# A change to a kernel

A Trainium2 kernel in raw Bass. Each change is traced through the code before it is run; then its result is given, and at the end why.

## The inputs

From the reference program:

~~~python
D_MODEL = 1024
BATCH = 1
SEQ = 512
DEPTH = 1
DEC_BATCH = 8
DEC_SEQ = 4
PAST_LEN = 2048
PAGE_SIZE = 128
HEAD_DIM = 64
N_HEADS_A = 12
N_HEADS_B = 4
N_HEADS = N_HEADS_A + N_HEADS_B
WIDTH_A = N_HEADS_A * HEAD_DIM
WIDTH_B = N_HEADS_B * HEAD_DIM
DIL_PATTERNS = ((128, 1), (512, 4), (2048, 16))
MAX_WINDOW = 2048
BAND_BLOCK = 128
N_IDX_HEADS = 8
IDX_DIM = 64
TOPK_MAX = 256
Q_BLOCK = 128
N_BUCKETS = 32
REL_MAX_DIST = 2048
D_FF = 2816
D_PLE = 256
PROJ_SIZES = (WIDTH_A, WIDTH_A, WIDTH_A, WIDTH_B, HEAD_DIM, HEAD_DIM, N_IDX_HEADS * IDX_DIM, IDX_DIM, N_IDX_HEADS)
D_PROJ = sum(PROJ_SIZES)
B_ROW = 2 * HEAD_DIM + IDX_DIM
ALPHA = (2 * DEPTH) ** 0.25
BETA = (8 * DEPTH) ** -0.25
LN_EPS = 1e-5
kernel_name = "hymba_dilated_dsa_macaron_decoder_step"
_row_gather = jax.vmap(lambda a, i: a[i])
_drawn_inputs = setup_inputs
def setup_inputs(seed: int = 0) -> dict:
    key = jax.random.key(seed)
    ks = jax.random.split(key, 24)
    n_pages = PAST_LEN // PAGE_SIZE
    n_used = DEC_BATCH * n_pages
    n_pool = n_used + max(1, n_used // 4)
    w_buf = min(MAX_WINDOW, PAST_LEN)
    nrm = lambda k, shape, scale: jax.random.normal(k, shape, jnp.float32) * scale
    page_table = jax.random.permutation(ks[6], n_pool)[:n_used].reshape(DEC_BATCH, n_pages).astype(jnp.int32)
    return {
        "x_prompt": nrm(ks[0], (BATCH, SEQ, D_MODEL), 1.0),
        "x_sample": nrm(ks[1], (DEC_BATCH, DEC_SEQ, D_MODEL), 1.0),
        "cache_a_kv": nrm(ks[2], (DEPTH, DEC_BATCH, w_buf, 2, N_HEADS_A, HEAD_DIM), 1.0),
        "cache_b": nrm(ks[3], (DEPTH, n_pool, PAGE_SIZE, B_ROW), 1.0),
        "page_table": page_table,
        "p_prompt": nrm(ks[4], (DEPTH, BATCH, SEQ, D_PLE), 1.0),
        "p_sample": nrm(ks[5], (DEPTH, DEC_BATCH, DEC_SEQ, D_PLE), 1.0),
        "ln_g": 1.0 + nrm(ks[7], (DEPTH, 3, D_MODEL), 0.02),
        "ln_b": nrm(ks[8], (DEPTH, 3, D_MODEL), 0.02),
        "ffn1_wi": nrm(ks[9], (DEPTH, D_MODEL, 2 * D_FF), D_MODEL ** -0.5),
        "ffn1_wo": nrm(ks[10], (DEPTH, D_FF, D_MODEL), BETA * D_FF ** -0.5),
        "w_in": nrm(ks[11], (DEPTH, D_MODEL, D_PROJ), D_MODEL ** -0.5),
        "kidx_ln_g": 1.0 + nrm(ks[12], (DEPTH, IDX_DIM), 0.02),
        "kidx_ln_b": nrm(ks[13], (DEPTH, IDX_DIM), 0.02),
        "w_out": nrm(ks[14], (DEPTH, D_MODEL, D_MODEL), BETA * D_MODEL ** -0.5),
        "ffn2_wi": nrm(ks[15], (DEPTH, D_MODEL, 2 * D_FF), D_MODEL ** -0.5),
        "ffn2_wo": nrm(ks[16], (DEPTH, D_FF, D_MODEL), BETA * D_FF ** -0.5),
        "ple_proj": nrm(ks[17], (DEPTH, D_PLE, D_MODEL), D_PLE ** -0.5),
        "ple_gate": nrm(ks[18], (DEPTH, D_MODEL, D_MODEL), D_MODEL ** -0.5),
        "rel_bias": nrm(ks[19], (N_BUCKETS, N_HEADS), 0.5),
    }
def setup_inputs(seed=0):
    import zlib
    import numpy as np
    out = dict(_drawn_inputs(seed))
    spreads = {}
    factors = {}
    for name, (base, spread) in spreads.items():
        noise = np.random.default_rng([zlib.crc32(name.encode()), seed]).standard_normal(out[name].shape)
        drawn = base * np.exp(spread * noise) if base else spread * noise
        out[name] = __import__('jax').numpy.asarray(drawn.astype(out[name].dtype))
    for name, factor in factors.items():
        out[name] = (out[name] * factor).astype(out[name].dtype)
    return out
~~~

## The kernel

This version passes the check below. Parts that the changes do not touch are left out, as marked.

~~~python
from contextlib import ExitStack
from math import log
import concourse.bass as bass
import numpy as np
from concourse import mybir
F32 = mybir.dt.float32
F32R = mybir.dt.float32r
I32 = mybir.dt.int32
ACT = mybir.ActivationFunctionType
ALU = mybir.AluOpType
AX = mybir.AxisListType
D_MODEL, SEQ, DEC_BATCH, DEC_SEQ, PAST, PAGE = 1024, 512, 8, 4, 2048, 128
HD, HEADS_A, HEADS_B, IDX_HEADS = 64, 12, 4, 8
D_FF, D_PLE, BUCKETS, REL_MAX = 2816, 256, 32, 2048
ROW_B = 3 * HD
WIDTH_A = HEADS_A * HD
# ... lines 17 to 19 left out
TOPK_PROMPT, TOPK_DEC = 128, 256
IDX_SCALE = HD ** -0.5 * IDX_HEADS ** -0.5
NEG = -1.0e30
TAKEN = -3.0e38
TAKEN_LIMIT = -2.0e38
NDEC = DEC_BATCH * DEC_SEQ
T = SEQ + NDEC
# ... lines 27 to 32 left out
QB_BLOCKS = SEQ // 128
PAGES = PAST // PAGE
C_QI, C_IDX, C_KV, C_KA, C_VA, C_QA, C_QB, N_PROJ = 0, 4, 5, 6, 12, 18, 24, 26
# ... lines 36 to 47 left out
STAGE_TILES = {name: tiles for name, _, tiles in STAGES}
# ... lines 49 to 68 left out
def build_program(nc, x_t, p_t, cache_a, cache_b, page_table, ln, kidx_g, kidx_b, w, rel_bias,
                  rel_rows, consts, onehots, patterns, mask_new, toeplitz, y_t, kv_a_t, a_sample, kv_b_t, ki_b):
    ctx = ExitStack()
    with ctx:
# ... lines 73 to 92 left out
        CP = sb("consts_sb", [128, 352])
        BIAS_A = sb("bias_a", [128, KEYS_A])
        BIAS_N = sb("bias_a_new", [128, 4, NDEC])
# ... lines 96 to 100 left out
        SMALL = sb("small", [128, 96])
        e_at = place["at"]
        IDENT = CP[:, 0:128]
# ... lines 104 to 119 left out
        MNEW = sb("mask_new_sb", [128, 4, NDEC], at=h_at + 24576)
# ... lines 121 to 126 left out
        PROJ = sb("proj", [128, N_PROJ, T], at=h_at)
        vp_at = h_at + N_PROJ * T * 4
        VP = sb("v_prompt", [128, QB_BLOCKS, WIDTH_A], at=vp_at)
        wk_at = vp_at + QB_BLOCKS * WIDTH_A * 4
        TOE = sb("bias_toeplitz", [128, 2, SEQ], at=wk_at)
        PTS = sb("probs_t", [128, 2, SEQ], at=wk_at + 10240)
        MSK = sb("topk_work", [128, 3, SEQ], at=wk_at + 14336)
        TM = sb("bias_masked", [128, 2, SEQ], at=wk_at + 20480)
        KIT = sb("kidx_t", [128, T], at=wk_at + 24576)
        assert wk_at + 24576 + T * 4 <= h_end
        LP = [sb(f"logits{i}", [128, SEQ], at=wk_at + 4096 + 2048 * i if i < 3 else wk_at + 24576) for i in range(4)]
        KI0 = sb("kidx_wi_tok", [128, 5, 72], at=wk_at + 20480)
        KIN = sb("kidx_norm", [128, 5, 128], at=wk_at + 20480 + 1440)
        RL = sb("idx_relu", [128, 2, SEQ], at=wk_at + 10240)
        KIPT = sb("kidx_pages_t", [128, 2, 4, 128], at=wk_at + 4096)
        RLD = sb("idx_relu_dec", [128, 2, 2, 128], at=wk_at + 8192)
        KNEW = sb("k_a_new_tok", [NDEC, WIDTH_A], at=y_at)
        VNEW = sb("v_a_new_tok", [NDEC, WIDTH_A], at=y_at + 3072)
# ... lines 145 to 150 left out
        SC = sb("idx_scores", [NDEC, PAST + NDEC], at=e_at)
# ... lines 152 to 159 left out
        VBT = sb("kv_b_tok", [128, QB_BLOCKS, 128], at=split_at + 18432)
        VBN = sb("kv_b_new_tok", [NDEC, 128], at=split_at + 20480)
# ... lines 162 to 165 left out
        KNT = sb("k_a_new_t", [128, 6, NDEC], at=raw_at + 10112)
# ... lines 167 to 169 left out
        STA = sb("logits_a", [128, 4, ALL_A], at=h_at + 65536)
        STB = sb("logits_b", [128, PAST + NDEC], at=h_at + 65536 + 14848)
        OA = sb("out_a", [128, WIDTH_A], at=h_at + 65536 + 23168)
        OB = sb("out_b", [128, 128], at=h_at + 65536 + 26240)
        VN2 = sb("v_a_new", [NDEC, WIDTH_A], at=h_at + 65536 + 26752)
        assert h_at + 65536 + 26752 + 3072 <= h_end
        SM_MINS, SM_MIN, SM_DEN, SM_BMAX, SM_BSUM = 64, 76, 80, 84, 90
        BANK = [ctx.enter_context(nc.psum_tensor(f"bank{i}", [128, 512], F32)) for i in range(8)]
        REV_DRAM = nc.dram_tensor("rev_bias", [16, 128, 640], F32, kind="Internal").ap()
        names = """setup_in ids_in ln_in ones_done relt_done tables_ps rev_in rev_out
# ... lines 180 to 183 left out
            proj_a proj_d kiw_ps ki_var ki_std kin_done kit_ps kit_sb kb2_done tr_ps tr_a tr_d qblocks_done
            ix_ps ix_relu ix_acc wsel_ps wsel_done kp_t kp_sb kp_sc kp_relu kp_sum kp_row ix_causal
            topk_prompt_done sc_ps logits_done exp_done den_done probs_done pt_ps pt_sb pv_done o_sb tm_done
            new_rows_out proj_out copy_done
            oh_in kv_b_new_in q_free vnew_in
            ka_t ka_sb ka_sc ka_logits expa_done
            topk_dec_done kc_ready kc_ready_d kb_t kb_sb kb_sc b_logits b_max b_exp b_den
            pt_ps2 pt_a pt_d vb_all ob_sb oa_sb ob_t va_used va_pair ot_done o_tail o_tail_rest
            oh_ready o_ready dve_step""".split()
        S = {n: ctx.enter_context(nc.semaphore(n)) for n in names}
        raw_loaded = [ctx.enter_context(nc.semaphore(f"raw_loaded{i}")) for i in range(RAW_SLOTS)]
        toe_in = [ctx.enter_context(nc.semaphore(f"toe_in{i}")) for i in range(2)]
        ar_in = [ctx.enter_context(nc.semaphore(f"ar_in{i}")) for i in range(4)]
        pg_in = [ctx.enter_context(nc.semaphore(f"pg_in{i}")) for i in range(4)]
        kv_in = [ctx.enter_context(nc.semaphore(f"kv_in{i}")) for i in range(8)]
        x_in = [ctx.enter_context(nc.semaphore(f"x_in{i}")) for i in range(2)]
        y_out = [ctx.enter_context(nc.semaphore(f"y_out{i}")) for i in range(2)]
        block = ctx.enter_context(nc.Block())
        UP_ITERS = KF // 2
        SCORE_BANK = [BANK[0], BANK[1], BANK[6], BANK[7]]
        N_STEPS = 4 * (HEADS_A + HEADS_B)
        def raw_slot(u0, j):
            return (u0 + j) % RAW_SLOTS
# ... lines 207 to 224 stand in the diff
        PT_DONE_D = [(9 + 2 * a) // 2 for a in range(3)]
        def pt_group(i):
            if 2 <= i < 7:
                return "b", i - 2, 0
            j = i if i < 2 else i - 5
            return "a", j // 2, j % 2
        def pt_copies(i):
            which, q, part = pt_group(i)
            bank = BANK[5 + i % 2]
            if which == "b":
                if q == 4:
                    return [(PTB[0:32, 16, :], bank[0:32, 0:128])]
                return [(PTB[:, 4 * q:4 * q + 4, :].rearrange("p g n -> p (g n)"), bank[:, :])]
            if part == 0:
                return [(PTA[:, q % 2, 0:4, :].rearrange("p g n -> p (g n)"), bank[:, :])]
            return [(PTA[:, q % 2, 4:7, :].rearrange("p g n -> p (g n)"), bank[:, 0:384]),
                    (PTA[0:32, q % 2, 7, :], bank[0:32, 384:512])]
        def load_kv_page(eng, q):
            g, b = q // DEC_BATCH, q % DEC_BATCH
            page = eng.value_load(PAGE_IDS[0:1, b * PAGES + g:b * PAGES + g + 1], min_val=0, max_val=cache_b.shape[0] - 1)
# ... lines 245 to 247 left out
        def _(sp):
# ... lines 249 to 261 left out
            def load_stage(name, first, iters, copies=0, copy0=0):
                with sp.Fori(first, iters) as i:
# ... lines 264 to 301 left out
            for c in range(N_PROJ):
# ... lines 303 to 305 left out
                elif 11 <= c < 7 + PAGES:
# ... lines 307 to 310 left out
                elif 8 <= c < 11:
                    cache_copy(28 + c)
            sp.dma_start(ki_b, KIN[:, :, 0:HD]).then_inc(S["proj_out"], 16)
            sp.wait_ge(S["proj_a"], N_PROJ)
            sp.wait_ge(S["proj_d"], N_PROJ)
            sp.dma_start(kv_a_t.rearrange("c p n -> p c n"), PROJ[:, C_KA:C_KA + 12, 0:SEQ]).then_inc(S["proj_out"], 16)
            sp.dma_start(kv_b_t, PROJ[:, C_KV, :]).then_inc(S["proj_out"], 16)
            def load_rows(n, kv, b, k):
# ... lines 319 to 324 left out
                if k < STRIDED_BLOCKS:
                    src = cache_a[b, 512 * k:512 * k + 512, cols].rearrange("(j r) n -> j r n", r=16)[:, 0:4, :]
                else:
                    r0 = PAST - 512 + 128 * (k - STRIDED_BLOCKS)
                    src = cache_a[b, r0:r0 + 128, cols]
                sp.dma_start(AR[:, n % 4, :], src).then_inc(ar_in[n % 4], 16)
# ... lines 331 to 334 left out
            sp.wait_ge(S["tr_a"], 6)
            sp.wait_ge(S["tr_d"], 5)
            for b in range(DEC_BATCH):
                for kv, t in ((0, KNEW), (1, VNEW)):
# ... lines 339 to 345 left out
            for n in range(4, 56):
                load_rows(n, 0, n // 7, n % 7)
                while page_at < min(64, (5 * (n - 3) + 3) // 4):
# ... lines 349 to 375 left out
        def _(pool):
# ... lines 377 to 383 left out
            def rests(name, first, iters):
                with pool.Fori(first, iters) as i:
                    for j in range(4):
                        rest(name, i, j)
            def x_rest(k, new):
                nc.gpsimd.tensor_tensor(XL[:, k, :], new, XH[:, k, :].bitcast(F32), ALU.subtract
                                        ).then_inc(S["x_ready"], 1)
            def ln_rest(which, nxt):
                for j in range(2):
                    rest(nxt, 0, j)
                for m in range(KD):
                    pool.wait_ge(S["xh_ln"], KD * which + m + 1)
                    pool.wait_ge(S["xn_done"], KD * which + m + 1)
                    x_rest(m, XN[:, m % 2, :])
                for j in range(2, 4):
                    rest(nxt, 0, j)
            nc.gpsimd.memset(ONES[:], 1.0 / D_MODEL).then_inc(S["ones_done"], 1)
            for k in range(KD):
                pool.wait_ge(S["xh_ready"], k + 1)
                x_rest(k, Y[:, k, :])
# ... lines 404 to 420 stand in the diff
                pool.dma_start(TOE[:, h % 2, :], row).then_inc(toe_in[h % 2], 16)
# ... lines 422 to 428 stand in the diff
                    hh, ii = HEADS_A + (n - 2) // 3, (n - 2) % 3 + 1
                    pool.wait_ge(S["logits_done"], 4 * hh + ii + 1)
                nk = 128 * (i + 1)
                nc.gpsimd.tensor_tensor(TM[:, n % 2, 0:nk], TOE[:, h % 2, SEQ - nk:SEQ],
                                        MSK[:, i - 1, 0:nk], ALU.add).then_inc(S["tm_done"], 1)
            load_bias(0)
            load_bias(1)
            for n in range(N_STEPS):
                h, i = n // 4, n % 4
                pool.wait_ge(S["den_done"], n + 1)
                l = LP[n % 4][:, 0:128 * (i + 1)]
                nc.gpsimd.tensor_scalar(l, l, SMALL[:, 40 + i:41 + i], None, ALU.mult).then_inc(S["probs_done"], 1)
                if i == 3 and h + 2 < HEADS_A + HEADS_B:
                    pool.wait_ge(S["logits_done"], 4 * (h + 1))
                    load_bias(h + 2)
                m = n + 2
                if 4 * HEADS_A <= m < N_STEPS and m % 4:
                    mask_bias(m // 4, m % 4)
            pool.wait_ge(S["ids_in"], 16)
# ... lines 448 to 459 left out
            for c in range(KD):
                pool.wait_ge(S["oh_ready"], c + 1)
                nc.gpsimd.tensor_tensor(OL_[:, c, 0:SEQ], OT[:, c, 0:SEQ], OH_[:, c, 0:SEQ].bitcast(F32), ALU.subtract
                                        ).then_inc(S["o_ready"], 1)
            pool.wait_ge(S["o_tail"], 1)
            nc.gpsimd.tensor_tensor(OL_[:, :, SEQ:T], OT[:, :, SEQ:T], OH_[:, :, SEQ:T].bitcast(F32), ALU.subtract
# ... lines 466 to 473 left out
        def _(act):
            def high(u0, i, j, tiles):
# ... lines 476 to 479 left out
                nc.scalar.activation(WH[:, s, 0:tiles, :], RAW[:, slot, 0:tiles, :], ACT.Copy
# ... lines 481 to 500 left out
            def layer_norm(which):
                act.wait_ge(S["mean_ps"], which + 1)
                for n, (a, b) in enumerate(HALVES):
                    last = nc.scalar.activation(MEAN[:, a:b], BANK[4 + n][:, 0:HALF], ACT.Copy)
# ... lines 505 to 523 left out
                high_of(FIRST["wo1"] + 2 * m + 2)
                high_of(FIRST["wo1"] + 2 * m + 3)
            layer_norm(0)
            def project(c):
                u0 = FIRST["w_in"]
                if c + 2 < N_PROJ:
                    high(u0, (c + 2) // 4, (c + 2) % 4, 8)
                act.wait_ge(S["unit_used"], u0 + c + 1)
                nc.scalar.activation(PROJ[:, c, 0:HALF], BANK[2 * (c % 2)][:, 0:HALF], ACT.Copy,
                                     scale=HD ** -0.5 if c >= C_QA else 1.0).then_inc(S["proj_a"], 1)
            def relu_prompt(n):
                nk = 128 * (n // IDX_HEADS + 2)
                act.wait_ge(S["ix_ps"], n + 1)
                if n >= 2:
                    act.wait_ge(S["ix_acc"], n - 1)
                nc.scalar.activation(RL[:, n % 2, 0:nk], BANK[5][:, 0:nk], ACT.Relu).then_inc(S["ix_relu"], 1)
            def relu_dec(g):
                act.wait_ge(S["kp_sc"], g + 1)
                if g >= 2:
                    act.wait_ge(S["kp_sum"], g - 1)
# ... lines 544 to 549 stand in the diff
            nc.scalar.activation(SMALL[:, 10:15], SMALL[:, 10:15], ACT.Sqrt).then_inc(S["ki_std"], 1)
            for c in range(7, IDX_FROM):
                project(c)
            act.wait_ge(S["kit_ps"], 1)
            nc.scalar.activation(KIT[:, 0:SEQ], BANK[5][:, 0:SEQ], ACT.Copy)
            nc.scalar.activation(KIT[:, SEQ:T], BANK[6][:, 0:32], ACT.Copy).then_inc(S["kit_sb"], 1)
            for s in range(PAGES + 3):
                if s < PAGES:
                    act.wait_ge(S["kp_t"], s + 1)
                    if s >= 2:
                        act.wait_ge(S["kp_sc"], s - 1)
                    nc.scalar.activation(KIPT[:, s % 2, :, :].rearrange("p a k -> p (a k)"), BANK[4][:, :],
                                         ACT.Copy).then_inc(S["kp_sb"], 1)
                if s < 8:
                    relu_prompt(3 * s)
                if 1 <= s < PAGES + 2:
                    relu_dec(s - 1)
# ... lines 567 to 579 stand in the diff
                    act.wait_ge(S["logits_done"], n + 1)
                    l = LP[n % 4][:, 0:nk]
                    nc.scalar.activation(l, l, ACT.Exp, bias=SMALL[:, 32 + n % 4:33 + n % 4], scale=-1.0,
                                         accum_out=SMALL[:, 36 + n % 4:37 + n % 4]).then_inc(S["exp_done"], 1)
                if n >= 3:
                    k = n - 3
                    nk = 128 * (k % 4 + 1)
                    act.wait_ge(S["pt_ps"], k + 1)
                    if k >= 2:
                        act.wait_ge(S["pv_done"], k - 1)
                    nc.scalar.activation(PTS[:, k % 2, 0:nk], BANK[2 + k % 2][:, 0:nk], ACT.Copy
                                         ).then_inc(S["pt_sb"], 1)
            def exp_a(a):
                act.wait_ge(S["ka_logits"], a + 1)
                nc.scalar.activation(STA[:, a, :], STA[:, a, :], ACT.Exp, bias=SMALL[:, SM_MIN + a:SM_MIN + a + 1],
                                     scale=-1.0, accum_out=SMALL[:, SM_DEN + a:SM_DEN + a + 1]
                                     ).then_inc(S["expa_done"], 1)
            for n in range(56):
                act.wait_ge(S["ka_t"], n + 1)
                if n >= 2:
                    act.wait_ge(S["ka_sc"], n - 1)
                b0 = 2 * (n % 2)
                nc.scalar.activation(KTA[:, n % 2, 0:512], BANK[b0][:, :], ACT.Copy)
                nc.scalar.activation(KTA[:, n % 2, 512:768], BANK[b0 + 1][:, 0:256], ACT.Copy
# ... lines 604 to 606 left out
            for g in range(PAGES):
# ... lines 608 to 610 left out
                nc.scalar.activation(KTB[:, g % 2, :], BANK[5 + g % 2][:, :], ACT.Copy).then_inc(S["kb_sb"], 1)
# ... lines 612 to 614 left out
            for j in range(5):
                nk = 512 if j < 4 else NDEC
                last = nc.scalar.activation(STB[:, 512 * j:512 * j + nk], BANK[j][:, 0:nk], ACT.Exp,
                                            bias=SMALL[:, SM_BMAX + 5:SM_BMAX + 6], scale=1.0,
                                            accum_out=SMALL[:, SM_BSUM + j:SM_BSUM + j + 1])
            last.then_inc(S["b_exp"], 1)
            for i in range(0, N_PT, 2):
                act.wait_ge(S["pt_ps2"], i + 1)
                for dst, src in pt_copies(i):
                    last = nc.scalar.activation(dst, src, ACT.Copy)
# ... lines 625 to 648 left out
        def _(dve):
# ... lines 650 to 734 left out
            def project(c):
                dve.wait_ge(S["unit_used"], FIRST["w_in"] + c + 1)
                v.tensor_scalar_mul(PROJ[:, c, HALF:T], BANK[2 * (c % 2) + 1][:, 0:HALF],
                                    HD ** -0.5 if c >= C_QA else 1.0).then_inc(S["proj_d"], 1)
# ... lines 739 to 744 left out
            for k in range(5):
                last = v.bn_stats(SMALL[:, 16 + 6 * k:22 + 6 * k], KI0[:, k, 0:HD])
            own.done(last)
            for k in range(5):
                last = v.bn_aggr(SMALL[:, 2 * k:2 * k + 2], SMALL[:, 16 + 6 * k:22 + 6 * k])
            own.done(last)
            v.tensor_scalar_add(SMALL[:, 10:15], SMALL[:, 1:10:2], LN_EPS).then_inc(S["ki_var"], 1)
            dve.wait_ge(S["ki_std"], 1)
            own.done(v.reciprocal(SMALL[:, 10:15], SMALL[:, 10:15]))
            for k in range(5):
                last = v.tensor_scalar(KIN[:, k, 0:HD], KI0[:, k, 0:HD], SMALL[:, 2 * k:2 * k + 1],
                                       SMALL[:, 10 + k:11 + k], ALU.subtract, ALU.mult)
# ... lines 757 to 762 left out
            for h2 in range(2):
                lo = slice(64 * h2, 64 * h2 + 64)
                for b2 in range(2):
                    up = slice(64 * b2, 64 * b2 + 64)
                    qi = PROJ[lo, C_QI:C_QI + 4, SEQ:T].rearrange("p c (a b t) -> p a c b t", b=2, t=4)[:, :, :, b2, :]
# ... lines 768 to 774 left out
            def index_sum(n):
                i, h = n // IDX_HEADS + 1, n % IDX_HEADS
                nk = 128 * (i + 1)
                dve.wait_ge(S["ix_relu"], n + 1)
                weight = KI0[:, i, HD + h:HD + h + 1]
                if h == 0:
                    last = v.tensor_scalar_mul(MSK[:, i - 1, 0:nk], RL[:, n % 2, 0:nk], weight)
                else:
                    dve.wait_ge(S["ix_acc"], n)
                    last = v.scalar_tensor_tensor(MSK[:, i - 1, 0:nk], RL[:, n % 2, 0:nk], weight,
                                                  MSK[:, i - 1, 0:nk], ALU.mult, ALU.add)
                last.then_inc(S["ix_acc"], 1)
            def index_row(g):
                dve.wait_ge(S["kp_sum"], g + 1)
                if g < PAGES:
                    last = v.tensor_copy(SC[:, 128 * g:128 * g + 128], BANK[7][0:32, 0:128])
                else:
                    last = v.tensor_tensor(SC[:, PAST:PAST + NDEC], BANK[7][0:32, 0:NDEC], MASK_NEW_IX, ALU.add)
                last.then_inc(S["kp_row"], 1)
            def take_eight(scores, top):
                own.done(v.max(top, scores))
                own.done(v.match_replace(scores, top, scores, TAKEN))
# ... lines 797 to 808 stand in the diff
                    index_row(s - 2)
                if s < 8:
                    for n in range(3 * s, 3 * s + 3):
# ... lines 812 to 828 stand in the diff
                dve.wait_ge(S["lo_ready"], FIRST["w_out"])
                v.memset(QBLKA[:], 0.0)
                own.done(v.memset(QBLKB[:], 0.0))
                v.tensor_copy(KNT[:], PROJ[:, C_KA:C_KA + 6, SEQ:T])
                for h2 in range(2):
                    lo = slice(64 * h2, 64 * h2 + 64)
                    for c in range(6):
                        col = 8 * c + 4 * h2
                        v.tensor_copy(QBLKA[lo, c, 0:384].rearrange("p (b r) -> p b r", b=DEC_BATCH)[:, :, col:col + 4],
                                      PROJ[lo, C_QA + c, SEQ:T].rearrange("p (b t) -> p b t", t=4))
                    for b2 in range(2):
                        up = slice(64 * b2, 64 * b2 + 64)
                        qb = PROJ[lo, C_QB:C_QB + 2, SEQ:T].rearrange("p c (a b t) -> p a c b t", b=2, t=4)[:, :, :, b2, :]
                        last = v.tensor_copy(QBLKB[up, :, :].rearrange("p a (b c h t) -> p a b c h t", b=2, c=2, h=2)
                                             [:, :, b2, :, h2, :], qb)
                last.then_inc(S["qblocks_done"], 1)
            def invert(n):
                dve.wait_ge(S["exp_done"], n + 1)
                c = n % 4
                v.reciprocal(SMALL[:, 40 + c:41 + c], SMALL[:, 36 + c:37 + c]).then_inc(S["den_done"], 1)
            def take_out(q):
                dve.wait_ge(S["pv_done"], 8 * q + 8)
                v.tensor_copy(OT[:, q, 0:SEQ], BANK[4 + q % 2][:, :]).then_inc(S["o_sb"], 1)
            dve.wait_ge(S["new_rows_out"], 16 * 2 * DEC_BATCH)
            dec_rounds = 0
            for n in range(N_STEPS):
                h, i = n // 4, n % 4
                nk = 128 * (i + 1)
                dve.wait_ge(S["sc_ps"], n + 1)
                if n >= 4:
                    dve.wait_ge(S["pt_ps"], n - 3)
                if h < HEADS_A or i == 0:
                    dve.wait_ge(toe_in[h % 2], 16 * (h // 2 + 1))
                    bias = TOE[:, h % 2, SEQ - nk:SEQ]
                else:
                    t = 3 * (h - HEADS_A) + i - 1
                    dve.wait_ge(S["tm_done"], t + 1)
                    bias = TM[:, t % 2, 0:nk]
                v.tensor_tensor_reduce(out=LP[n % 4][:, 0:nk], in0=SCORE_BANK[n % 4][:, 0:nk], in1=bias, scale=-1.0,
                                       scalar=3.0e38, op0=ALU.add, op1=ALU.min,
                                       accum_out=SMALL[:, 32 + i:33 + i]).then_inc(S["logits_done"], 1)
                if n >= 1:
# ... lines 871 to 880 stand in the diff
                    dec_rounds += 1
                if n == 20:
                    decode_queries()
# ... lines 884 to 890 stand in the diff
                    taken_to_mask(SC[:]).then_inc(S["topk_dec_done"], 1)
                dve.wait_ge(S["ka_sc"], 14 * (a + 1))
                lo_bank, hi_bank = BANK[4 + 2 * (a % 2)], BANK[5 + 2 * (a % 2)]
                for j, (src, bias, c0, c1) in enumerate((
                        (lo_bank[:, :], BIAS_A[:, 0:512], 0, 512),
                        (hi_bank[:, 0:384], BIAS_A[:, 512:KEYS_A], 512, KEYS_A),
                        (hi_bank[:, 384:416], BIAS_N[:, a, :], KEYS_A, ALL_A))):
                    last = v.tensor_tensor_reduce(out=STA[:, a, c0:c1], in0=src, in1=bias, scale=-1.0,
                                                  scalar=3.0e38, op0=ALU.add, op1=ALU.min,
                                                  accum_out=SMALL[:, SM_MINS + 3 * a + j:SM_MINS + 3 * a + j + 1])
                own.done(last)
                v.tensor_reduce(SMALL[:, SM_MIN + a:SM_MIN + a + 1], SMALL[:, SM_MINS + 3 * a:SM_MINS + 3 * a + 3],
                                AX.X, ALU.min).then_inc(S["ka_logits"], 1)
            for g in range(PAGES):
                if g % 4 == 0:
                    for queue in range(2):
                        dve.wait_ge(kv_in[g // 4 + 4 * queue], 16 * 2 * DEC_BATCH)
                if g >= 2:
                    dve.wait_ge(S["kb_t"], g - 1)
# ... lines 910 to 912 left out
            own.done(v.reciprocal(SMALL[:, SM_DEN:SM_DEN + 4], SMALL[:, SM_DEN:SM_DEN + 4]))
            dve.wait_ge(S["b_logits"], 1)
            for j in range(5):
                nk = 512 if j < 4 else NDEC
                last = v.tensor_reduce(SMALL[:, SM_BMAX + j:SM_BMAX + j + 1], BANK[j][:, 0:nk], AX.X, ALU.max)
            own.done(last)
            own.done(v.tensor_reduce(SMALL[:, SM_BMAX + 5:SM_BMAX + 6], SMALL[:, SM_BMAX:SM_BMAX + 5], AX.X, ALU.max))
            v.tensor_scalar_mul(SMALL[:, SM_BMAX + 5:SM_BMAX + 6], SMALL[:, SM_BMAX + 5:SM_BMAX + 6], -1.0
                                ).then_inc(S["b_max"], 1)
            dve.wait_ge(S["b_exp"], 1)
            own.done(v.tensor_reduce(SMALL[:, SM_BMAX:SM_BMAX + 1], SMALL[:, SM_BSUM:SM_BSUM + 5], AX.X, ALU.add))
            own.done(v.reciprocal(SMALL[:, SM_BMAX:SM_BMAX + 1], SMALL[:, SM_BMAX:SM_BMAX + 1]))
            def pt_out(i):
                dve.wait_ge(S["pt_ps2"], i + 1)
                for dst, src in pt_copies(i):
                    last = v.tensor_copy(dst, src)
# ... lines 929 to 932 left out
            v.tensor_scalar_mul(OB[:], BANK[7][:, 0:128], SMALL[:, SM_BMAX:SM_BMAX + 1]).then_inc(S["ob_sb"], 1)
            dve.wait_ge(S["ob_t"], 1)
            for b2 in range(2):
                up = slice(64 * b2, 64 * b2 + 64)
                for h2 in range(2):
                    lo = slice(64 * h2, 64 * h2 + 64)
                    last = v.tensor_copy(
                        OT[lo, 6:8, SEQ:T].rearrange("p c (a b t) -> p c a b t", b=2, t=4)[:, :, :, b2, :],
                        BANK[4][up, 0:128].rearrange("p (a b c h t) -> p c a b h t", a=4, b=2, c=2, h=2)[:, :, :, b2, h2, :])
            last.then_inc(S["ot_done"], 1)
            for c in range(KD):
                v.tensor_copy(OH_[:, c, 0:SEQ], OT[:, c, 0:SEQ]).then_inc(S["oh_ready"], 1)
            pt_out(7)
            for a in range(4):
# ... lines 947 to 952 left out
                rden = SMALL[:, SM_DEN + a:SM_DEN + a + 1]
# ... lines 954 to 956 left out
                for c in range(6):
                    bank, col = (BANK[7], 128 * c) if c < 4 else (BANK[4], 128 * (c - 4))
                    for h2 in range(2):
                        lo = slice(64 * h2, 64 * h2 + 64)
                        q = 8 * c + 4 * h2
                        last = v.tensor_copy(OT[lo, c, SEQ + 8 * a:SEQ + 8 * a + 8].rearrange("p (b t) -> p b t", t=4),
                                             bank[lo, col:col + 128].rearrange("p (b r) -> p b r", b=2)[:, :, q:q + 4])
                last.then_inc(S["ot_done"], 1)
            dve.wait_ge(S["ot_done"], 5)
            v.tensor_copy(OH_[:, :, SEQ:T], OT[:, :, SEQ:T]).then_inc(S["o_tail"], 1)
# ... lines 967 to 986 left out
        def _(pe):
# ... lines 988 to 997 left out
            def unit(u0, i, j, banks, high, low, k0, count, first, last_tile, ready=None, between=None):
                s = (u0 + j) % 2
                pe.wait_ge(S["lo_ready"], u0 + i * 4 + j + 1)
                for t in range(count):
# ... lines 1002 to 1004 left out
                    last = tile(banks, s, t, [half(high, k, n) for n in range(2)], [half(low, k, n) for n in range(2)],
                                first and t == 0, last_tile and t == count - 1)
# ... lines 1007 to 1051 left out
            for bank, c0, c1 in ((BANK[0], 0, 512), (BANK[1], 512, KEYS_A)):
                mm(bank[:, 0:c1 - c0], rela, OH[:].rearrange("p k n -> p (k n)")[:, c0:c1], start=True, stop=False)
                mm(bank[:, 0:c1 - c0], LNC[:, KEYS_A:1024], LNC[:, c0:c1], start=False, stop=True)
# ... lines 1055 to 1060 left out
            def project(c, ready=None, between=None):
                if c >= 2:
                    pe.wait_ge(S["proj_a"], c - 1)
                    pe.wait_ge(S["proj_d"], c - 1)
                unit(FIRST["w_in"], c // 4, c % 4, BANK[2 * (c % 2):2 * (c % 2) + 2], XH, XL, 0, KD, True, True,
                     ready, between).then_inc(S["unit_used"], 1)
            tr = nc.tensor.transpose
            for c in range(7):
                project(c, ready=KD if c == 0 else None)
            pe.wait_ge(S["proj_a"], C_IDX + 1)
            pe.wait_ge(S["proj_d"], C_IDX + 1)
            for k in range(5):
                n = 128 if k < 4 else NDEC
                last = tr(BANK[4][0:n, 72 * k:72 * k + 72], PROJ[0:72, C_IDX, 128 * k:128 * k + n], IDENT[0:72, 0:72])
            last.then_inc(S["kiw_ps"], 1)
            mm(BANK[7][:, 0:32], SEL_HEAD, PROJ[64:72, C_IDX, SEQ:T], start=True, stop=True).then_inc(S["wsel_ps"], 1)
# ... lines 1077 to 1079 left out
            for k in range(4):
                tr(BANK[5][:, 128 * k:128 * k + 128], KIN[:, k, :], IDENT)
            tr(BANK[6][:, 0:32], KIN[0:32, 4, :], IDENT[0:32, 0:32]).then_inc(S["kit_ps"], 1)
# ... lines 1083 to 1085 left out
            def index_prompt(n):
                i, h = n // IDX_HEADS + 1, n % IDX_HEADS
                nk = 128 * (i + 1)
                if n >= 1:
                    pe.wait_ge(S["ix_relu"], n)
                lo = slice(64 * (h % 2), 64 * (h % 2) + 64)
                mm(BANK[5][:, 0:nk], PROJ[lo, C_QI + h // 2, 128 * i:128 * i + 128], KIT[lo, 0:nk],
                   start=True, stop=True).then_inc(S["ix_ps"], 1)
            def index_transposes(g):
# ... lines 1095 to 1097 left out
                for p in range(4):
                    last = tr(BANK[4][:, 128 * p:128 * p + 128],
                              PG[:, g % 4, 2 * p:2 * p + 2, :].rearrange("p b n -> p (b n)"), IDENT)
                last.then_inc(S["kp_t"], 1)
            def index_scores(g):
                if g < PAGES:
                    pe.wait_ge(S["kp_sb"], g + 1)
                if g >= 1:
                    pe.wait_ge(S["kp_relu"], g)
                nk = 128 if g < PAGES else NDEC
                for p in range(4):
                    keys = KIPT[:, g % 2, p, :] if g < PAGES else KIT[:, SEQ:T]
                    last = mm(BANK[6][64 * (p % 2):64 * (p % 2) + 64, 128 * (p // 2):128 * (p // 2) + nk],
                              QIB[:, p, :], keys, start=True, stop=True)
                last.then_inc(S["kp_sc"], 1)
            def index_sum(g):
                pe.wait_ge(S["kp_relu"], g + 1)
                if g >= 1:
                    pe.wait_ge(S["kp_row"], g)
                nk = 128 if g < PAGES else NDEC
# ... lines 1118 to 1123 stand in the diff
                        index_sum(s - 2)
                    if t == 3 and 1 <= s < PAGES + 2:
# ... lines 1126 to 1131 stand in the diff
                    project(IDX_FROM + s, between=between)
                else:
                    for t in range(KD - 1):
                        between(t)
# ... lines 1136 to 1159 stand in the diff
            def scores(n):
                h, i = n // 4, n % 4
                if n >= 4:
                    pe.wait_ge(S["logits_done"], n - 3)
                nk = 128 * (i + 1)
                base = 64 * (h % 2)
                lo = slice(base, base + 64)
                if h < HEADS_A:
                    keys = PROJ[lo, C_KA + h // 2, 0:nk]
                else:
                    keys = KB2[lo, 0:nk] if base else PROJ[lo, C_KV, 0:nk]
                mm(SCORE_BANK[n % 4][:, 0:nk], PROJ[lo, C_QA + h // 2, 128 * i:128 * i + 128], keys,
                   start=True, stop=True).then_inc(S["sc_ps"], 1)
            def transposed(n):
                pe.wait_ge(S["probs_done"], n + 1)
                if n >= 2:
                    pe.wait_ge(S["pt_sb"], n - 1)
                for j in range(n % 4 + 1):
                    last = tr(BANK[2 + n % 2][:, 128 * j:128 * j + 128], LP[n % 4][:, 128 * j:128 * j + 128], IDENT)
                last.then_inc(S["pt_ps"], 1)
            def values(n):
                h, i = n // 4, n % 4
                q, base = h // 2, 64 * (h % 2)
# ... lines 1183 to 1185 left out
                for j in range(i + 1):
                    val = VP[:, j, 64 * h:64 * h + 64] if h < HEADS_A else VBT[:, j, HD:128]
                    last = mm(BANK[4 + q % 2][base:base + 64, 128 * i:128 * i + 128], val,
                              PTS[:, n % 2, 128 * j:128 * j + 128], start=j == 0, stop=j == i)
                last.then_inc(S["pv_done"], 1)
            for n in range(N_STEPS + 4):
                if n < N_STEPS:
                    scores(n)
# ... lines 1194 to 1214 left out
            for n in range(57):
                if n < 56:
# ... lines 1217 to 1219 left out
                    for c in range(6):
                        last = tr(BANK[2 * (n % 2) + c // 4][:, 128 * (c % 4):128 * (c % 4) + 128],
                                  AR[:, n % 4, 128 * c:128 * c + 128], IDENT)
# ... lines 1223 to 1227 left out
            for j in range(5):
                nk = 512 if j < 4 else NDEC
# ... lines 1230 to 1233 left out
            mm(BANK[4][:, 0:32], QBLKB[:].rearrange("p a n -> p (a n)"), KB2[:, SEQ:T], start=False, stop=False,
               skip_group_check=True)
            for g in range(PAGES + 1):
                if g < PAGES:
# ... lines 1238 to 1243 left out
                    for p in range(4):
                        last = tr(BANK[5 + g % 2][:, 128 * p:128 * p + 128],
                                  KC[g % 2][:, 2 * p:2 * p + 2, :].rearrange("p b n -> p (b n)"), IDENT)
# ... lines 1247 to 1255 left out
            for j in range(5):
                nk = 512 if j < 4 else NDEC
# ... lines 1258 to 1260 left out
            def pt_transposes(i):
# ... lines 1262 to 1266 left out
                for j in range(4 if which == "a" or q < 4 else 1):
                    k = 4 * (part if which == "a" else q) + j
                    n = 128
                    if which == "a":
                        c0 = 128 * k
                        if k == 7:
                            n = NDEC
                        src = STA[:, q, c0:c0 + n]
                    else:
                        if k == 16:
                            n = NDEC
                        src = STB[:, 128 * k:128 * k + n]
                    last = tr(BANK[5 + i % 2][0:n, 128 * j:128 * j + 128], src, IDENT)
# ... lines 1280 to 1298 left out
            def out_transposes_a(a):
                pe.wait_ge(S["oa_sb"], a + 1)
                pe.wait_ge(S["ot_done"], a + 1)
                for c in range(6):
                    bank, col = (BANK[7], 128 * c) if c < 4 else (BANK[4], 128 * (c - 4))
                    last = tr(bank[:, col:col + 128], OA[:, 128 * c:128 * c + 128], IDENT)
                last.then_inc(S["ob_t"], 1)
            for a in range(4):
                if a >= 2:
                    pe.wait_ge(S["oa_sb"], a - 1)
                for b in (2 * a, 2 * a + 1):
                    rows = slice(64 * (b % 2), 64 * (b % 2) + 64)
                    for k in range(8):
# ... lines 1312 to 1322 left out
                        elif b % 2:
# ... lines 1324 to 1327 left out
                        if b % 2 == 0 and k == 3:
                            if a == 0:
                                pe.wait_ge(S["ob_sb"], 1)
                                tr(BANK[4][:, 0:128], OB[:], IDENT).then_inc(S["ob_t"], 1)
# ... lines 1332 to 1364 left out
def log_count(d):
    count = sum(((d >= 0) & (d <= window) & (d % dil == 0)).astype(int) for window, dil in PATTERNS)
    return np.where(count > 0, np.log(np.maximum(count, 1)), NEG)
def shape_constants():
# ... lines 1369 to 1377 left out
    mask_new = np.where(batch == kb, log_count((p % 4)[:, None, None] - kt), NEG).astype(np.float32)
# ... lines 1379 to 1381 left out
    consts[0:32, 128:160] = np.where(own & (kt[None, :] <= kt[:, None]), 0.0, NEG)
# ... lines 1383 to 1399 left out
    toeplitz[33] = np.where(d >= 0, 0.0, NEG)
# ... lines 1401 to 1404 left out
def kernel(x_prompt, x_sample, cache_a_kv, cache_b, page_table, p_prompt, p_sample, ln_g, ln_b,
# ... lines 1406 to 1409 left out
    def features(a, b, chunks):
        both = np.concatenate([np.asarray(a).reshape(SEQ, -1), np.asarray(b).reshape(NDEC, -1)])
# ... lines 1412 to 1418 left out
    wa, wb, wi_ = WIDTH_A, HEADS_B * HD, IDX_HEADS * HD
    w_in0 = np.asarray(w_in)[0]
    at = np.cumsum([0, wa, wa, wa, wb, HD, HD, wi_, HD, IDX_HEADS])
    qa, ka, va, qb, kb, vb, qi, ki, wi = (w_in0[:, at[n]:at[n + 1]] for n in range(9))
    pad = np.zeros((D_MODEL, 128 - HD - IDX_HEADS), w_in0.dtype)
# ... lines 1424 to 1453 left out
    outs = {
        "y_t": (KD, 128, T), "kv_a_t": (12, 128, SEQ), "a_sample": (DEC_BATCH, PAST, 2 * WIDTH_A),
# ... lines 1456 to 1465 left out
    kv = r["out_kv_a_t"].reshape(2, HEADS_A, HD, SEQ).transpose(3, 0, 1, 2)
    row_b = np.concatenate([r["out_kv_b_t"].T, r["out_ki_b"].transpose(1, 0, 2).reshape(640, HD)[:T]], axis=1)
    return (
        y[:SEQ].reshape(1, SEQ, D_MODEL), y[SEQ:].reshape(DEC_BATCH, DEC_SEQ, D_MODEL),
        kv.reshape(1, 1, SEQ, 2, HEADS_A, HD),
        r["out_a_sample"].reshape(1, DEC_BATCH, PAST, 2, HEADS_A, HD),
        row_b[:SEQ].reshape(1, 1, SEQ, ROW_B), row_b[SEQ:].reshape(1, DEC_BATCH, DEC_SEQ, ROW_B),
    )
~~~

## The check

Each version is built for the chip and then run in the instruction-level simulator with its race detector on. The run must end, and the outputs must be finite and agree with the reference within bounds. A version can fail by a data race, a semaphore race, a deadlock, NaN or inf, wrong values, a read of memory that it has not written, or a refusal by the build. The simulator fills memory that was never written with NaN and refuses most reads of bytes that still belong to an earlier tile. The race detector takes semaphore waits and drains, with what follows from them, as order. Queue order serves between TensorE's matmuls and transposes, except in the row-tile case below; on another engine it does not order a compute instruction's write after an earlier compute instruction's read, whatever the distance. It also counts as data races, when nothing orders them, two engines on one PSUM bank and 32-partition quadrant, reads included; two matmuls from different row tiles of one tiling mode into one bank and quadrant; and two Pool instructions in which different Q7 cores both read or both write the same 16 partitions, the cores being counted from each operand's start partition. A wait on an engine's compute instruction covers its earlier compute instructions. Most reads of SBUF or PSUM bytes last written under another tensor's name are refused, padding included.

## Change 1, to the kernel above

~~~diff
--- before.py
+++ after.py
@@ -207,18 +207,21 @@
         def half(t, k, n):
             a, b = HALVES[n]
             return t[:, k, a:b]
+        TR_FROM, TR_IN_SLOTS, TR_GROUPS = 8, 9, 11
+        def tr_bank(g):
+            return BANK[5] if g < TR_IN_SLOTS else BANK[4 + 2 * (g - TR_IN_SLOTS)]
         def tr_copies(g):
-            bank = BANK[2 + g % 6]
+            bank = tr_bank(g)
             if g < 6:
                 return [(VP[:, :, :].rearrange("p a n -> p (a n)")[:, 512 * g:512 * g + 512], bank[:, :])]
             if g == 6:
+                return [(KNEW[:, 0:512], bank[0:32, :])]
+            if g == 7:
+                return [(KNEW[:, 512:768], bank[0:32, 0:256]), (VNEW[:, 0:256], bank[0:32, 256:512])]
+            if g == 8:
+                return [(VNEW[:, 256:768], bank[0:32, :])]
+            if g == 9:
                 return [(VBT[:, :, :].rearrange("p a n -> p (a n)"), bank[:, :])]
-            if g == 7:
-                return [(KNEW[:, 0:512], bank[0:32, :])]
-            if g == 8:
-                return [(KNEW[:, 512:768], bank[0:32, 0:256]), (VNEW[:, 0:256], bank[0:32, 256:512])]
-            if g == 9:
-                return [(VNEW[:, 256:768], bank[0:32, :])]
             return [(VBN[:, 0:HD], bank[0:32, HD:128]), (VBN[:, HD:128], bank[0:32, HD:128])]
         IDX_FROM, N_PT = 9, 13
         PT_DONE_A = [(9 + 2 * a + 1) // 2 for a in range(3)]
@@ -404,17 +407,16 @@
             rests("wi1", 0, UP_ITERS)
             rests("wo1", 0, 4)
             ln_rest(0, "w_in")
-            def causal():
-                for i in range(1, QB_BLOCKS):
-                    pool.wait_ge(S["ix_acc"], IDX_HEADS * i)
-                    d = MSK[:, i - 1, 128 * i:128 * i + 128]
-                    nc.gpsimd.affine_select(out=d, in_=d, compare_op=ALU.is_ge, fill=NEG, base=0,
-                                            pattern=[[-1, 128]], channel_multiplier=1
-                                            ).then_inc(S["ix_causal"], 1)
+            def causal(i):
+                pool.wait_ge(S["ix_acc"], IDX_HEADS * i)
+                d = MSK[:, i - 1, 128 * i:128 * i + 128]
+                nc.gpsimd.affine_select(out=d, in_=d, compare_op=ALU.is_ge, fill=NEG, base=0,
+                                        pattern=[[-1, 128]], channel_multiplier=1
+                                        ).then_inc(S["ix_causal"], 1)
             for c in range(4, N_PROJ):
                 rest("w_in", c // 4, c % 4)
-                if c == 18:
-                    causal()
+                if c in (13, 16, 19):
+                    causal((c - 10) // 3)
             pool.wait_ge(S["rev_out"], 16)
             def load_bias(h):
                 row = bass.AP(REV_DRAM.tensor, 640 * 128 * h + 127, [[639, 128], [1, SEQ]])
@@ -422,7 +424,7 @@
             def mask_bias(h, i):
                 n = 3 * (h - HEADS_A) + i - 1
                 if n == 0:
-                    pool.wait_ge(S["topk_prompt_done"], 1)
+                    pool.wait_ge(S["topk_prompt_done"], 3)
                     pool.wait_ge(S["proj_out"], 48)
                 pool.wait_ge(toe_in[h % 2], 16 * (h // 2 + 1))
                 if n >= 2:
@@ -544,6 +546,11 @@
                 nk = 128 if g < PAGES else NDEC
                 src = BANK[6][:, 0:256].rearrange("p (a k) -> p a k", a=2)[:, :, 0:nk]
                 nc.scalar.activation(RLD[:, g % 2, :, 0:nk], src, ACT.Relu).then_inc(S["kp_relu"], 1)
+            def token_major(g):
+                act.wait_ge(S["tr_ps"], g + 1)
+                for dst, src in tr_copies(g):
+                    last = nc.scalar.activation(dst, src, ACT.Copy)
+                last.then_inc(S["tr_a"], 1)
             for c in range(7):
                 project(c)
             act.wait_ge(S["ki_var"], 1)
@@ -567,13 +574,11 @@
                 if s < 8:
                     relu_prompt(3 * s + 1)
                     relu_prompt(3 * s + 2)
+                if 0 <= s - TR_FROM < TR_IN_SLOTS and (s - TR_FROM) % 2 == 0:
+                    token_major(s - TR_FROM)
                 if IDX_FROM + s < N_PROJ:
                     project(IDX_FROM + s)
-            for g in range(0, 11, 2):
-                act.wait_ge(S["tr_ps"], g + 1)
-                for dst, src in tr_copies(g):
-                    last = nc.scalar.activation(dst, src, ACT.Copy)
-                last.then_inc(S["tr_a"], 1)
+            token_major(10)
             for n in range(N_STEPS + 3):
                 if n < N_STEPS:
                     nk = 128 * (n % 4 + 1)
@@ -797,12 +802,19 @@
             def taken_to_mask(scores):
                 return v.tensor_scalar(scores, scores, TAKEN_LIMIT, NEG, ALU.is_ge, ALU.mult)
             def prompt_round(n):
-                b = n % 3
-                take_eight(MSK[:, b, 0:128 * (b + 2)], SMALL[:, 16:24])
-                if n == 3 * TOPK_PROMPT // 8 - 1:
-                    for b in range(3):
-                        last = taken_to_mask(MSK[:, b, 0:128 * (b + 2)])
-                    last.then_inc(S["topk_prompt_done"], 1)
+                b, first = n // (TOPK_PROMPT // 8), n % (TOPK_PROMPT // 8) == 0
+                if first:
+                    dve.wait_ge(S["ix_causal"], b + 1)
+                scores = MSK[:, b, 0:128 * (b + 2)]
+                take_eight(scores, SMALL[:, 16:24])
+                if n % (TOPK_PROMPT // 8) == TOPK_PROMPT // 8 - 1:
+                    taken_to_mask(scores).then_inc(S["topk_prompt_done"], 1)
+            def token_major(g):
+                dve.wait_ge(S["tr_ps"], g + 1)
+                for dst, src in tr_copies(g):
+                    last = v.tensor_copy(dst, src)
+                last.then_inc(S["tr_d"], 1)
+            PROMPT_ROUNDS = [0, 0, 0, 0, 5, 6, 5, 4, 4, 4, 4, 4, 4, 4, 4]
             rounds = 0
             for s in range(PAGES + 3):
                 if s >= 2:
@@ -812,17 +824,12 @@
                         index_sum(n)
                 if IDX_FROM + s < N_PROJ:
                     project(IDX_FROM + s)
-                if s == 8:
-                    dve.wait_ge(S["ix_causal"], 3)
-                if s >= 8:
-                    for _ in range(3):
-                        prompt_round(rounds)
-                        rounds += 1
-            for g in range(1, 11, 2):
-                dve.wait_ge(S["tr_ps"], g + 1)
-                for dst, src in tr_copies(g):
-                    last = v.tensor_copy(dst, src)
-                last.then_inc(S["tr_d"], 1)
+                if 0 <= s - TR_FROM < TR_IN_SLOTS and (s - TR_FROM) % 2:
+                    token_major(s - TR_FROM)
+                for _ in range(PROMPT_ROUNDS[s] if s < len(PROMPT_ROUNDS) else 0):
+                    prompt_round(rounds)
+                    rounds += 1
+            token_major(9)
             v.tensor_copy(KB2[0:64, SEQ:T], PROJ[0:64, C_KV, SEQ:T])
             v.tensor_copy(KB2[64:128, :], PROJ[0:64, C_KV, :]).then_inc(S["kb2_done"], 1)
             def decode_queries():
@@ -871,10 +878,7 @@
                     invert(n - 1)
                 if n >= 12 and (n - 12) % 8 == 0:
                     take_out((n - 12) // 8)
-                if rounds < 48:
-                    prompt_round(rounds)
-                    rounds += 1
-                elif n % 4 == 1:
+                if n % 4 == 1:
                     own.done(v.max(SMALL[0:32, 24:32], SC[:]))
                 elif n % 4 == 3:
                     own.done(v.match_replace(SC[:], SMALL[0:32, 24:32], SC[:], TAKEN))
@@ -884,7 +888,7 @@
             invert(N_STEPS - 1)
             take_out(7)
             for a in range(4):
-                while dec_rounds < TOPK_DEC // 8 - 6 * (3 - a):
+                while dec_rounds < TOPK_DEC // 8 - 4 * (3 - a):
                     take_eight(SC[:], SMALL[0:32, 24:32])
                     dec_rounds += 1
                 if a == 3:
@@ -1118,6 +1122,28 @@
                 for a in range(2):
                     last = mm(BANK[7][0:32, 0:nk], WB[:, a, :], RLD[:, g % 2, a, 0:nk], start=a == 0, stop=a == 1)
                 last.then_inc(S["kp_sum"], 1)
+            def token_major(g):
+                if g == 0:
+                    pe.wait_ge(S["ix_relu"], 3 * IDX_HEADS)
+                elif g < TR_IN_SLOTS:
+                    pe.wait_ge(S["tr_a"] if g % 2 else S["tr_d"], (g + 1) // 2)
+                if g == 1:
+                    pe.wait_ge(S["proj_a"], C_VA + 6)
+                    pe.wait_ge(S["proj_d"], C_VA + 6)
+                for q in range(4):
+                    if g < 6:
+                        blk, c = (4 * g + q) // 6, (4 * g + q) % 6
+                        src, n = PROJ[:, C_VA + c, 128 * blk:128 * blk + 128], 128
+                    elif g < 9:
+                        src, n = PROJ[:, C_KA + 4 * (g - 6) + q, SEQ:T], NDEC
+                    elif g == 9:
+                        src, n = PROJ[:, C_KV, 128 * q:128 * q + 128], 128
+                    elif q == 0:
+                        src, n = PROJ[:, C_KV, SEQ:T], NDEC
+                    else:
+                        break
+                    last = tr(tr_bank(g)[0:n, 128 * q:128 * q + 128], src, IDENT)
+                last.then_inc(S["tr_ps"], 1)
             for s in range(PAGES + 3):
                 def between(t):
                     if t == 0 and s >= 2:
@@ -1126,6 +1152,8 @@
                         index_scores(s - 1)
                     if t in (1, 4, 6) and s < 8:
                         index_prompt(3 * s + (1, 4, 6).index(t))
+                    if t == 5 and 0 <= s - TR_FROM < TR_IN_SLOTS:
+                        token_major(s - TR_FROM)
                 if s < PAGES:
                     index_transposes(s)
                 if IDX_FROM + s < N_PROJ:
@@ -1136,24 +1164,8 @@
             pe.wait_ge(S["proj_a"], N_PROJ)
             pe.wait_ge(S["proj_d"], N_PROJ)
             pe.wait_ge(S["kp_row"], PAGES + 1)
-            for g in range(11):
-                bank = BANK[2 + g % 6]
-                if g >= 6:
-                    pe.wait_ge(S["tr_a"] if g % 2 == 0 else S["tr_d"], (g - 6) // 2 + 1)
-                for q in range(4):
-                    if g < 6:
-                        blk, c = (4 * g + q) // 6, (4 * g + q) % 6
-                        src, n = PROJ[:, C_VA + c, 128 * blk:128 * blk + 128], 128
-                    elif g == 6:
-                        src, n = PROJ[:, C_KV, 128 * q:128 * q + 128], 128
-                    elif g < 10:
-                        src, n = PROJ[:, C_KA + 4 * (g - 7) + q, SEQ:T], NDEC
-                    elif q == 0:
-                        src, n = PROJ[:, C_KV, SEQ:T], NDEC
-                    else:
-                        break
-                    last = tr(bank[0:n, 128 * q:128 * q + 128], src, IDENT)
-                last.then_inc(S["tr_ps"], 1)
+            token_major(9)
+            token_major(10)
             pe.wait_ge(S["tr_a"], 6)
             pe.wait_ge(S["tr_d"], 5)
             pe.wait_ge(S["kb2_done"], 1)
~~~

### Trace

Step 1. The hunks in order.
- Helpers: `TR_FROM=8`, `TR_IN_SLOTS=9`, `TR_GROUPS=11`. `tr_bank` gives BANK[5] for g 0..8, BANK[4] for 9, BANK[6] for 10. Groups 6..9 are renumbered (KNEW, KNEW/VNEW, VNEW, VBT).
- Pool: `causal(i)` runs at c = 13, 16, 19; `mask_bias` waits `topk_prompt_done` 3.
- ACT: `token_major(g)` for even g at s = 8..16, and g = 10 after the loop.
- DVE: `prompt_round` goes block by block, with an `ix_causal` wait; odd groups sit inside the loop; `PROMPT_ROUNDS` is the schedule; g = 9 comes after the loop.
- DVE attention loop: prompt rounds removed, so the SC rounds start at n = 1.
- DVE decode: the bound becomes 32-4*(3-a).
- PE: `token_major` inside `between` at t = 5, with groups 9 and 10 after the loop.

Step 2. Group contents. Groups 0..5 read C_VA+c for blocks 0..3 and fill VP columns 512g, 3072 in all. Group 6 reads chunks 6..9 into KNEW 0:512. Group 7 reads 10..13: two K chunks to KNEW 512:768 and two V chunks to VNEW 0:256. Group 8 reads 14..17 into VNEW 256:768. Group 9 takes four C_KV blocks, group 10 the 32 new columns. The PE source list and `tr_copies` agree in every case, and each transpose has K = 128 with IDENT.

Step 3. Are the projected chunks ready? Group 0 runs at s = 8 within `project(17)`, whose opening wait is `proj_a`, `proj_d` >= 16. That covers chunks 0..15, and group 0 reads 12..15. Group 1 reads 16, 17, 12, 13 and waits for `C_VA + 6` = 18 on both semaphores, which is chunk 17. Later groups inherit it.

Step 4. BANK[5] reuse. The last prompt score is n = 23 at s = 7; its reader is the ACT Relu, and group 0 waits `ix_relu` 24. Group 1 waits `tr_a` 1, group 2 `tr_d` 3//2 = 1, group 3 `tr_a` 2, group 4 `tr_d` 2, group 8 `tr_d` 4. Each is exactly the previous group's copy. No two engines are on the bank at once. The open projection accumulates in BANK[0..3], so no zero region is shared with it.

Step 5. Groups 9 and 10 have no tr wait. BANK[4] was last read by the ACT copy for s = 15, and `index_scores(15)` waits `kp_sb` 16. BANK[6] was last read by `relu_dec(16)`, and `index_sum(16)` waits `kp_relu` 17. Both waits precede `token_major(9)` on PE. Group 8's reader of BANK[5] is covered by `tr_a` 6 before attention uses that bank. Totals: ACT 0,2,4,6,8,10 = 6; DVE 1,3,5,7,9 = 5. These match the waits on PE and SP.

Step 6. Can the loop deadlock? ACT at s = 8 runs `relu_dec(7)`, then `token_major(0)`, then `project(17)`. PE increments `tr_ps` at t = 5 of the same project, after `index_scores(7)` at t = 3, so ACT's project is not needed first. `high` for chunk 19 lies in ACT's `project(17)`, and chunks 17 and 18 got theirs in projects 15 and 16. DVE at s = 9 does `project(18)` first, then group 1; PE needs its `tr_d` only at s = 10. At s = 16, group 8 sits in `project(25)`, still a project slot. No cycle appears.

Step 7. Causal timing. Pool after `rest` 13 waits `ix_acc` 8, reached at DVE s = 2 (n = 6, 7, 8). PE may run through chunk 13 meanwhile. After 16 it waits 16, reached at s = 5 with n = 15, inside project 14, whose rest is earlier. After 19 it waits 24, reached at s = 7, project 16. DVE waits `ix_causal` 1 at s = 4 (chunk 13 already split), 2 at s = 7 (chunk 16), 3 at s = 11 (chunk 20). At s = 4, Pool's missing condition is `ix_acc` 8, already given. No cycle here either.

Step 8. Prompt rounds. 5+6+5 = 16 for block 0 at s = 4..6, 4*4 = 16 for block 1 at s = 7..10, 16 for block 2 at s = 11..14; sum 48. Each block gets 16 rounds of eight = 128, as before. Does block 0's max overlap index sums still under way? Those write MSK rows 1 and 2, while block 0 reads row 0. The read after DVE's own sums is ordered through `ix_acc` to Pool to `ix_causal`, which matters because the Trainium skill's VectorE page says the DRAIN does not make a same-engine read-after-write safe. `take_eight` closes both instructions with `own.done`, so the mask follows a finished replace. SMALL 16:24 was used by `bn_stats`, closed by `own.done` and consumed by `bn_aggr`, also closed.

Step 9. `topk_prompt_done` now reaches 3, and Pool waits 3. No other waiter is printed. TM overlays KI0 and KIN; all index sums precede the third increment on DVE, and `proj_out` 48 remains.

Step 10. SC is now read at n = 1. The last SC write is `index_row(16)`, raising `kp_row` to 17; PE waits that before group 9, and DVE waits `tr_ps` 10 before copying group 9. That closes the read-after-write. Max at n = 1, replace at n = 3, ... replace at n = 63 makes 16 rounds. Then 20, 24, 28, 32, so `taken_to_mask(SC[:])` sees 256 taken. The line incrementing `dec_rounds` follows the replace branch in the printed kernel.

Step 11. Earlier writes to overlaid space. VP occupies h_at+56576 to h_at+68864, between PROJ and the work area, clear of KIPT, RLD, RL, MSK and KIN. VBT and VBN lie in the split area and are still written after PE has finished every projection. KNEW and VNEW occupy y_at to y_at+6144 and are now written at s = 14..16, while the index work still reads QIB, WB and PG. The places of those three are in left-out lines. Y's size of 8*544*4 = 17408 bytes leaves 11264 beyond VNEW. No printed line puts a live buffer under KNEW.

Step 12. Names and operands: `tr` is defined ahead of use, and ACT and DVE copies read PSUM and write fp32 SBUF, which both engines may do. LP and PTS overlays start only after PE waits `tr_a` 6 and `tr_d` 5, which follow all index work.

Step 13. No fault is found. The riskiest new access is the shared BANK[5] in the loop, closed by `pe.wait_ge(S["tr_a"] if g % 2 else S["tr_d"], (g + 1) // 2)` and the `ix_relu` 24 wait. The residual doubt is the unseen placement beside KNEW and VNEW. The forecast is a pass.

Verdict before the run: it passes the check (chance of passing: 86 in 100).

### Result

The version passed the check.

## Why change 1 passed

A near version failed with a data race:

~~~text
RaceCondition: Single-core race (core 0)
READ(proj_84) without proper synchronization with prior op WRITE(proj_84) which is Activation instruction #206, but this READ is only synchronized with Activation instructions through #204.
Prior Instruction I-5709 : ACT Activation wait:S[unit_used]>=78 out=[dt.float32@proj_84_set+9248:[[14144, 128], [1, 272]]] in=[dt.float32@bank2_set:[[512, 128], [1, 272]], 0, 1, 0] func=ActivationFunctionType.Copy  update:S[proj_a]++1
[cut]
~~~

From that version to this one:

~~~diff
--- before.py
+++ after.py
@@ -1128,4 +1128,7 @@
                 elif g < TR_IN_SLOTS:
                     pe.wait_ge(S["tr_a"] if g % 2 else S["tr_d"], (g + 1) // 2)
+                if g == 1:
+                    pe.wait_ge(S["proj_a"], C_VA + 6)
+                    pe.wait_ge(S["proj_d"], C_VA + 6)
                 for q in range(4):
                     if g < 6:
~~~

The tight place is group 1, which PE issues at s = 9 inside `project(18)`. Its sources are `C_VA + c` for c = 4, 5, 0, 1, i.e. chunks 16, 17, 12 and 13. The opening wait of `project(18)` is `proj_a` and `proj_d` >= c - 1 = 17, which covers chunks 0 to 16 and misses 17. The bank wait does not help: group 1 waits `tr_a` 1, and ACT runs `token_major(0)` before `project(17)` at s = 8. What closes it is `pe.wait_ge(S["proj_a"], C_VA + 6)` with its `proj_d` twin, 12 + 6 = 18.

The near version lacks exactly these lines. Its message names an ACT write at proj_84+9248, and 9248 = 17 * 544, so this is chunk 17. The write waits `unit_used` >= 78 and raises `proj_a`. The reader was synchronized with ACT only through #204, while the write is #206. The reader's own line is cut, so group 1's transpose is the likely one. Later groups start at `project(19)`, whose wait is already 18. In the kernel before the change, all eleven of these transpose groups stood behind `proj_a` and `proj_d` >= `N_PROJ`.

The rule comes from the check and the message: a read of what another engine wrote needs a wait that covers its producer. The added wait cannot block, because both `project(17)` copies precede anything that needs group 1.

On a chip. No chip run of this version is shown, and a pass in the simulator leaves that open.

The trace in hindsight. Right forecast. Step 3 decided it: it lists chunks 16, 17, 12, 13 for group 1 and finds the wait for 18. It did not work out that the opening wait of `project(18)` gives only 17, the fact that makes the line necessary. Step 13 gave first place to BANK[5] instead, and step 6 did not test the new wait of 18 for a cycle; none arises. Step 11 rested on left-out lines for QIB, WB and PG; the pass settles, for the simulator, the doubt about buffers beside KNEW and VNEW.

To carry over. When transposes move from behind a wait for all projections into the projection loop, compare the highest chunk each group reads with the count its enclosing iteration has already waited for on every producing engine.
